# A change to a kernel

A Trainium2 kernel in raw Bass. Each change is traced through the code before it is run; then its result is given, and at the end why.

## The inputs

From the reference program:

~~~python
D_MODEL = 2048
BATCH = 1
SEQ = 256
DEPTH = 1
ATTN_WIDTH = D_MODEL // 2
ATTN_HEAD_DIM = 128
N_ATTN_HEADS = ATTN_WIDTH // ATTN_HEAD_DIM
SSM_WIDTH = D_MODEL - ATTN_WIDTH
SSM_HEAD_DIM = 64
N_SSM_HEADS = SSM_WIDTH // SSM_HEAD_DIM
N_SSM_GROUPS = 2
SSM_HEADS_PER_GROUP = N_SSM_HEADS // N_SSM_GROUPS
D_STATE = 128
SSM_CONV = 4
SSM_CHUNK = 256
SSM_CONV_CH = SSM_WIDTH + 2 * N_SSM_GROUPS * D_STATE
MOBA_BLOCK = 256
MOBA_TOPK = 3
MOBA_Q_CHUNK = 32
REL_BUCKETS = 32
REL_MAX_DIST = 128
FFN_DIM = 5632
FFN_CONV = 3
IN_COLS = 3 * ATTN_WIDTH + 2 * SSM_WIDTH + 2 * N_SSM_GROUPS * D_STATE + N_SSM_HEADS
EPS = 1e-6
GRID_W = 64
MEM_LEN = 256
NA_HEADS = 8
NA_HEAD_DIM = 128
NA_WIDTH = NA_HEADS * NA_HEAD_DIM
NA_ROWS_MAX = 8
NA_COLS = 16
MLA_HEADS = 8
MLA_Q_RANK = 512
MLA_KV_RANK = 256
MLA_NOPE_DIM = 128
MLA_ROPE_DIM = 64
MLA_V_DIM = 128
MLA_QK_DIM = MLA_NOPE_DIM + MLA_ROPE_DIM
MLA_WIDTH = MLA_HEADS * MLA_V_DIM
ROPE_THETA = 10000.0
Q_BLOCK = 128
X_HEADS = 4
def setup_inputs(seed=0):
    out = dict(first_inputs(seed))
    for name, value in second_inputs(seed + 1).items():
        if name != "x":
            out[name + "_2"] = value
    return out
def setup_inputs(seed=0):
    import zlib
    import numpy as np
    out = dict(_drawn_inputs(seed))
    spreads = {}
    factors = {'norm_mix_g': 2.761,
     'conv_ssm_b': 8.0,
     'd_skip': 4.111,
     'ssm_norm_g': 3.47,
     'norm_ffn_g': 3.278,
     'conv_ffn_b': 8.0,
     'ln_mix_2': 2.926,
     'q_norm_2': 8.0,
     'kv_norm_2': 4.916,
     'na_out_norm_2': 5.122,
     'mla_out_norm_2': 5.479,
     'ln_mem_2': 8.0,
     'mem_norm_2': 8.0,
     'ln_ffn_2': 5.037,
     'final_norm_2': 2.789}
    for name, (base, spread) in spreads.items():
        noise = np.random.default_rng([zlib.crc32(name.encode()), seed]).standard_normal(out[name].shape)
        drawn = base * np.exp(spread * noise) if base else spread * noise
        out[name] = __import__('jax').numpy.asarray(drawn.astype(out[name].dtype))
    for name, factor in factors.items():
        out[name] = (out[name] * factor).astype(out[name].dtype)
    return out
~~~

## The kernel

This version passes the check below. Parts that the changes do not touch are left out, as marked.

~~~python
from contextlib import ExitStack
import numpy as np
import concourse.bass as bass
from concourse import mybir
F32 = mybir.dt.float32
F32R = mybir.dt.float32r
I32 = mybir.dt.int32
ALU = mybir.AluOpType
ACT = mybir.ActivationFunctionType
AX_X = mybir.AxisListType.X
P = 128
D = 2048
S = 256
# ... lines 14 to 16 left out
MASKED = -3.0e38
# ... lines 18 to 21 left out
HD = 128
NH = 8
XH = 4
STATE_HEADS = 16
# ... lines 26 to 32 stand in the diff
for _name, _n in STREAM:
    T0[_name] = _t
# ... lines 35 to 41 stand in the diff
for _name, _n in GROUPS:
    G0[_name] = _g
# ... lines 44 to 46 left out
VEC = [("c", 16), ("b_ada", 96), ("mix_g", 16), ("attn_g", 8), ("ssm_g", 8), ("cs_w", 48),
# ... lines 48 to 54 left out
NVEC = _v
# ... lines 56 to 81 left out
NORM_GROUPS = dict(NORMS)
AL_XO = _a
def al_before(name):
    if name == "xo":
        return AL0["lnffn"]
    return AL0[name] + (4 if name == "lnffn" else 0)
def tmp_at(first):
# ... lines 89 to 95 stand in the diff
            return ctx.enter_context(nc.sbuf_tensor(name, shape, dt))
        def sem(name):
            return ctx.enter_context(nc.semaphore(name))
# ... lines 99 to 101 left out
        res = sb("res", [P, 16, S])
        a_hi = sb("a_hi", [P, 16, S], F32R)
        a_lo = sb("a_lo", [P, 16, S], F32R)
        arena = sb("arena", [P, 15 * 1024])
        work = sb("work", [P, 4096])
        rstd = sb("rstd", [P, 3 * S])
        vec = sb("vec", [P, NVEC])
        con = sb("con", [P, NCONST])
# ... lines 110 to 115 stand in the diff
            return arena[:, a:a + chunks * S].rearrange("p (c t) -> p c t", t=S)
        hidden = arena[:, 0:FC * S].rearrange("p (c t) -> p c t", t=S)
        ada_acc = arena[:, 11264:13312]
        ada_ring = arena[:, 13312:15360].rearrange("p (s n) -> p s n", s=2)
        q_r, k_r = region(0), region(1)
        v_r = arena[:, 4096:6144].rearrange("p (t n) -> p t n", t=2)
        xs_r, z_r, bc_r = region(3), region(4), region(5, 4)
        xtok = arena[:, 2048:4096].rearrange("p (t n) -> p t n", t=2)
        ckv_r, qn_r, kn_r = region(3), region(4), region(5)
# ... lines 125 to 130 stand in the diff
        logit = work[:, 1024:2048].rearrange("p (r n) -> p r n", r=2)
        prob = work[:, 2048:3072].rearrange("p (r n) -> p r n", r=2)
        probT = work[:, 3072:4096].rearrange("p (r n) -> p r n", r=2)
        conv = work[:, 0:2048].rearrange("p (r c t) -> p r c t", r=2, t=S)
        decay = work[:, 0:768].rearrange("p (r n) -> p r n", r=2)
        mix_m = work[:, 768:1536].rearrange("p (r n) -> p r n", r=2)
# ... lines 137 to 143 stand in the diff
        half_used = sem("half_used")
        evac = [sem("evac0"), sem("evac1")]
        evac_b = sem("evac_b")
        ones_ready = sem("ones_ready")
        ada_used, ada_summed, mod_ready = sem("ada_used"), sem("ada_summed"), sem("mod_ready")
        dve_step = sem("dve_step")
        sq_ready, sq_used, sum_done = sem("sq_ready"), sem("sq_used"), sem("sum_done")
        tmp_ready, ah_ready, al_ready = sem("tmp_ready"), sem("ah_ready"), sem("al_ready")
        res_ready = sem("res_ready")
        hid_ready, hs_ready, hl_ready = sem("hid_ready"), sem("hs_ready"), sem("hl_ready")
        silu_ready = sem("silu_ready")
        scr_stored, rel_landed = sem("scr_stored"), sem("rel_landed")
        rel_ps, rel_row = sem("rel_ps"), sem("rel_row")
# ... lines 157 to 163 stand in the diff
                                                sem("o_ready"), sem("o_evac"))
        c_ready = sem("c_ready")
        dt_exp, dt_done = sem("dt_exp"), sem("dt_done")
        xt_ready, xt_copied, gram_ready, gram_masked = (sem("xt_ready"), sem("xt_copied"),
                                                        sem("gram_ready"), sem("gram_masked"))
        seg_ready, seg_summed, decay_ready, m_ready, y_ready, y_done = (
            sem("seg_ready"), sem("seg_summed"), sem("decay_ready"), sem("m_ready"),
            sem("y_ready"), sem("y_done"))
# ... lines 172 to 178 left out
        def acc(G):
            return ps[:, 2 * (G % 2):2 * (G % 2) + 2, :].rearrange("p b (c t) -> p (b c) t", t=S)
        def acc_tok(G):
# ... lines 182 to 187 stand in the diff
            def stream_tile(t, slot, first=False):
# ... lines 189 to 215 stand in the diff
                    stream_tile(g * 4 + (93 + s), (93 + s) % 4)
            for t in range(93 + 4 * turns, TILES):
                stream_tile(t, t % 4)
            for q in range(4):
                sp.wait_ge(out_ready, q + 1)
# ... lines 221 to 236 left out
        def _(act):
            def hi(h, base):
                n = base if h is None else h + base
                tile_slot = (base // 2) % 4
                count = 16 * (base // 8 + 1)
                act.wait_ge(raw_landed[tile_slot], count if h is None else h * 2 + count)
                if h is not None or base >= SLOTS:
                    act.wait_ge(half_used, n - SLOTS + 1)
                act.copy(w_hi[:, base % 4],
                         raw[:, tile_slot, (base % 2) * HALF:(base % 2 + 1) * HALF]).then_inc(hi_ready, 1)
            def his(base, n, h=None):
                for i in range(n):
                    hi(h, base + i)
            def squares(name, source, ready):
                for q, (_, c, n, _, _) in enumerate(quads_of(NORM_GROUPS[name])):
                    ready(q)
                    k = SQ0[name] + q
                    if k >= 2:
                        act.wait_ge(sq_used, k - 1)
                    act.activation(sq[:, k % 2, 0:n * S].rearrange("p (c t) -> p c t", t=S), source(c, n),
                                   ACT.Square).then_inc(sq_ready, 1)
# ... lines 258 to 273 left out
            def evac_copy(G, dst):
                act.copy(dst, acc(G)).then_inc(evac[G % 2], 1)
# ... lines 276 to 296 stand in the diff
                    act.wait_ge(spill[G % 2], 16 * (G // 2))
# ... lines 298 to 316 stand in the diff
                group_done(H0["win"] + 8 * g)
# ... lines 318 to 329 left out
                elif g - 1 in (8, 9):
                    j = g - 1 - 8
                    act.activation(z_r[:, 4 * j:4 * j + 4, :], acc(G), ACT.Silu).then_inc(evac[G % 2], 1)
                else:
                    act.wait_ge(evac[G % 2], G // 2 + 1)
# ... lines 335 to 341 stand in the diff
                    for qt in range(2):
                        src = bass.AP(rel_dram.tensor, h * P * REL + S - 1 - P * qt, [[REL - 1, P], [1, S]])
                        act.dma_start(slot[:, qt * S:(qt + 1) * S], src).then_inc(bias_landed[u % 2], 16)
                else:
                    for qt in range(2):
                        for a in range(2):
                            off = (7 * h + 3 - 2 * qt - a) * GRID * NA_W + GRID - 1
                            src = bass.AP(rpb_dram.tensor, off,
                                          [[NA_W - 1, GRID], [GRID * NA_W, 4], [1, GRID]])
# ... lines 351 to 357 stand in the diff
                def exp(u):
                    act.wait_ge(max_ready, u + 1)
                    src = logit[:, u % 2, :] if biased else ps[:, 4 + u % 2, :]
                    for qt in range(2):
                        ins = act.activation(prob[:, u % 2, qt * S:(qt + 1) * S], src[:, qt * S:(qt + 1) * S],
                                             ACT.Exp, bias=small[:, 4 * (u % 2) + qt:4 * (u % 2) + qt + 1],
                                             scale=1.0 if biased else scale,
# ... lines 365 to 368 left out
                def copies(u):
                    act.wait_ge(pt_ready, u + 1)
                    act.copy(probT[:, u % 2, :], ps[:, 6 + u % 2, :]).then_inc(pt_copied, 1)
# ... lines 372 to 405 stand in the diff
                return q_r[:, c:c + n, :] if c < 8 else z_r[:, c - 8:c - 8 + n, :]
            def residual_ready(name):
                def wait(q):
# ... lines 409 to 412 left out
                    else:
# ... lines 414 to 420 stand in the diff
            his(H0["up"], 4)
            norm("ffn", lambda c, n: res[:, c:c + n, :], residual_ready("wout"), H0["up"])
            his(H0["up"] + 4, 4)
            def ffn_silu(par, G, i=None):
                act.wait_ge(evac[G % 2], G // 2 + 1 if i is None else i + (G // 2 + 1))
# ... lines 426 to 441 left out
            def down(name):
# ... lines 443 to 452 left out
                for n in range(2, 22):
                    act.wait_ge(half_used, base + 4 * (n - 1))
# ... lines 455 to 457 left out
            his(H0["win2"], 4)
# ... lines 459 to 487 stand in the diff
            issued = 4
            for i, (used, dst) in enumerate(dsts):
# ... lines 490 to 497 left out
                else:
                    if i == 2:
                        act.wait_ge(tmp_ready, tmp_at(al_before("qkv")) + 2)
                    act.copy(dst, acc(G)).then_inc(evac[G % 2], 1)
# ... lines 502 to 516 stand in the diff
                act.dma_start(vx_r[:, :, 512 * j:512 * j + 512], v_dram[j].rearrange("p (t n) -> p t n", t=2))\
                   .then_inc(reload_done, 16)
# ... lines 519 to 561 left out
        def _(pe):
            def wait_half(n):
                pe.wait_ge(hi_ready, n)
                pe.wait_ge(lo_ready, n)
            def half_T(slot, out4, c0, first, last, chunks=4, inc=True):
                for k in range(2):
                    for f in range(chunks):
                        w = slice(k * 512 + f * P, k * 512 + (f + 1) * P)
                        o = out4[:, f, :]
                        pe.matmul(o, w_hi[:, slot, w], a_hi[:, c0 + k, :], start=first and k == 0 and f % 2 == 0,
                                  stop=False, skip_group_check=True)
                        pe.matmul(o, w_hi[:, slot, w], a_lo[:, c0 + k, :], start=False, stop=False,
                                  skip_group_check=True)
                        mm = pe.matmul(o, w_lo[:, slot, w], a_hi[:, c0 + k, :], start=False,
                                       stop=last and k == 1, skip_group_check=True)
                mm.then_inc(half_used, 1)
            def half_N(slot, out2, c0, first, last, width=512):
                for k in range(2):
                    for t in range(2):
                        w = slice(k * 512, k * 512 + width)
                        a = slice(t * P, (t + 1) * P)
                        pe.matmul(out2[:, t, 0:width], a_hi[:, c0 + k, a], w_hi[:, slot, w],
                                  start=first and k == 0, stop=False, skip_group_check=True)
                        pe.matmul(out2[:, t, 0:width], a_lo[:, c0 + k, a], w_hi[:, slot, w],
                                  start=False, stop=False, skip_group_check=True)
                        mm = pe.matmul(out2[:, t, 0:width], a_hi[:, c0 + k, a], w_lo[:, slot, w],
                                       start=False, stop=last and k == 1, skip_group_check=True)
                mm.then_inc(half_used, 1)
            def al_quad(k):
                pe.wait_ge(al_ready, k)
            def group(kind, G, h0, al=None, i=None, chunks=4):
                n = G // 2
                pe.wait_ge(evac[G % 2], n if i is None else i + n) if (i is not None or n) else None
                for s in range(8):
                    wait_half(h0 + s + 1 if i is None else i * 16 + (h0 + s + 1))
                    if al is not None and s % 2 == 0:
                        al_quad(al + s // 2 + 1)
                    if kind == "T":
                        half_T((h0 + s) % 4, acc(G), 2 * s, s == 0, s == 7, chunks)
                    else:
                        half_N((h0 + s) % 4, acc_tok(G), 2 * s, s == 0, s == 7)
            def groups(kind, name, a, b, al=None):
                G, h = G0[name], H0[name]
                if al is not None:
                    group(kind, G + a, h + 8 * a, al)
                    a += 1
                if (b - a) // 2 >= 2:
                    n = (b - a) // 2
                    with pe.Fori(0, n) as i:
                        group(kind, G + a, h + 8 * a, i=i)
                        group(kind, G + a + 1, h + 8 * a + 8, i=i)
                    a += 2 * n
                for g in range(a, b):
                    group(kind, G + g, h + 8 * g)
            def sums(name):
                for q, (g, _, n, start, stop) in enumerate(quads_of(NORM_GROUPS[name])):
                    k = SQ0[name] + q
                    pe.wait_ge(sq_ready, k + 1)
                    for j in range(n):
                        mm = pe.matmul(ps[:, 4 + g // 2, (g % 2) * S:(g % 2) * S + S], ones[:, :],
# ... lines 622 to 624 left out
            def ada_sum(s):
# ... lines 626 to 628 left out
                for c in range(16):
                    mm = pe.matmul(ps[:, 7, c:c + 1], ada_acc[:, c * P:(c + 1) * P], ones[:, 0:1],
                                   start=True, stop=True, skip_group_check=True)
                mm.then_inc(ada_summed, 1)
            ident = const("ident")
# ... lines 634 to 645 stand in the diff
            ada_sum(2)
            groups("N", "win", 4, 6)
            groups("T", "win", 6, 8)
            ada_sum(3)
            groups("T", "win", 8, 11)
# ... lines 651 to 653 left out
            for t in range(2):
                for k in range(16):
# ... lines 656 to 662 left out
                    mm = pe.matmul(o, a_hi[:, k, a], w_lo[:, h % 4, w], start=False, stop=k == 15,
# ... lines 664 to 670 stand in the diff
                    h = u - u0
                    if u >= 2:
                        pe.wait_ge(exp_done, u - 1)
                    for qt in range(2):
                        o = ps[:, 4 + u % 2, qt * S:(qt + 1) * S]
                        a = slice(qt * P, (qt + 1) * P)
                        for c in range(chunks):
                            mm = pe.matmul(o, q_of(h, c)[:, a], k_of(h, c), start=c == 0,
                                           stop=c == chunks - 1 and rope is None, skip_group_check=True)
                        if rope is not None:
                            lo, qr, kr = rope(h)
                            mm = pe.matmul(o, qr[lo:lo + 64, a], kr[lo:lo + 64, :], start=False, stop=True,
                                           skip_group_check=True)
                    mm.then_inc(s_ready, 1)
                def turn(u):
# ... lines 686 to 691 stand in the diff
                                              prob[:, u % 2, qt * S + kt * P:qt * S + (kt + 1) * P], ident)
                    mm.then_inc(pt_ready, 1)
# ... lines 694 to 703 stand in the diff
                                           start=kt == 0, stop=kt == 1, skip_group_check=True)
                    mm.then_inc(o_ready, 1)
                scores(u0)
# ... lines 707 to 731 stand in the diff
                pe.matmul(ps[:, 4 + g, S:S + P], bc_r[:, g, P:S], bc_r[:, 2 + g, P:S], start=True,
                          stop=True, skip_group_check=True).then_inc(gram_ready, 1)
            tri, after = const("tri"), const("after")
            def segment(h):
                pe.wait_ge(seg_ready, h + 1)
# ... lines 737 to 743 stand in the diff
                pe.matmul(o[:, P:S], ones[:, :], r[:, S:S + P], start=False, stop=True,
# ... lines 745 to 747 left out
            def state_out(h):
                pe.wait_ge(m_ready, h + 1)
                c, lo = h // 2, 64 * (h % 2)
                if h == 0:
# ... lines 752 to 758 stand in the diff
                pe.matmul(o[:, P:S], xtok[:, 1, w], m[:, S:S + P], start=False, stop=True,
                          skip_group_check=True).then_inc(y_ready, 1)
            segment(0)
# ... lines 762 to 767 stand in the diff
            groups("T", "wout", 0, 4, al=al_before("mixin"))
            ada_sum(5)
            sums("ffn")
            groups("T", "up", 0, 22, al=al_before("ffn"))
            def down(name, hs0):
# ... lines 773 to 794 left out
            sums("fin")
# ... lines 796 to 803 stand in the diff
                G = G0["uq"] + g
                pe.wait_ge(evac[G % 2], G // 2)
# ... lines 806 to 822 left out
            pe.wait_ge(evac[(G + 1) % 2], (G + 1) // 2)
            for j, c in enumerate([0, 1, 2, 3, 6]):
                if j:
                    pe.wait_ge(rot_done, j)
# ... lines 827 to 833 stand in the diff
            pe.wait_ge(o_evac, 24)
            groups("T", "wout2", 0, 4, al=al_before("mixin2"))
            sums("lnmem")
            groups("T", "xq", 0, 4, al=al_before("lnmem"))
# ... lines 838 to 841 left out
            attention("x", lambda h, c: qx_r[:, 4 * h + c, :], lambda h, c: kx_r[:, 4 * h + c, :], vx_r,
                      chunks=4)
            pe.wait_ge(o_evac, 28)
            groups("T", "xo", 0, 4, al=al_before("xo"))
            sums("lnffn")
            groups("T", "gu", 0, 22, al=al_before("lnffn"))
# ... lines 848 to 851 left out
        def _(dve):
            steps = [0]
            def link(ins):
                steps[0] += 1
                ins.then_inc(dve_step, 1)
# ... lines 857 to 860 left out
            def ada_unit(u):
                s, k4 = u // 4, u % 4
                if k4 == 0 and s:
                    dve.wait_ge(ada_summed, s)
                for i in range(8):
                    n = 8 * u + i
                    dve.wait_ge(ada_landed[i % 2], 16 * (n // 2 + 1))
                    k, part = 4 * k4 + i // 2, i % 2
                    a = ada_acc[:, part * 1024:(part + 1) * 1024]
                    ck = small[:, 16 + k:17 + k]
                    if k == 0:
                        ins = dve.tensor_scalar(a, ada_ring[:, i % 2], ck, None, ALU.mult)
                    else:
                        dve.wait_ge(ada_used, n - 1)
                        ins = dve.scalar_tensor_tensor(out=a, in0=ada_ring[:, i % 2], scalar=ck, in1=a,
                                                       op0=ALU.mult, op1=ALU.add)
                    ins.then_inc(ada_used, 1)
# ... lines 878 to 980 left out
            def convolve(dst, src, w, b, taps, signal, extra=None):
# ... lines 982 to 984 left out
                for shift in range(1, taps):
                    settle(extra)
                    for c in range(4):
                        ins = dve.scalar_tensor_tensor(out=dst[:, c, shift:S], in0=src[:, c, 0:S - shift],
# ... lines 989 to 1000 left out
            def attention(kind, scale):
# ... lines 1002 to 1037 left out
                front(u0)
                for u in range(u0, u0 + n):
# ... lines 1040 to 1053 stand in the diff
            for u in range(8):
# ... lines 1055 to 1073 left out
            for t in range(2):
                ins = dve.tensor_tensor(dts[:, 0, 16 * t:16 * t + 16], acc_tok(G)[:, t, 0:16],
# ... lines 1076 to 1121 left out
            def mixing(h):
# ... lines 1123 to 1125 left out
                for t, (a, b) in enumerate([(0, S), (S, S + P)]):
                    ins = dve.scalar_tensor_tensor(out=mix_m[:, h % 2, a:b], in0=decay[:, h % 2, a:b],
                                                   scalar=dts[:, 10, 16 * t + h:16 * t + h + 1],
                                                   in1=gram[:, h // 8, a:b], op0=ALU.mult, op1=ALU.mult)
                ins.then_inc(m_ready, 1)
            def gate_y(c):
# ... lines 1132 to 1138 stand in the diff
            seg(1)
            for h in range(STATE_HEADS):
# ... lines 1141 to 1149 left out
            residual_groups("wout", gate=2, between=lambda g: ada_unit(20 + g))
# ... lines 1151 to 1182 left out
            down("down", 0, gate=5)
# ... lines 1184 to 1192 stand in the diff
            for j, c in enumerate([0, 1, 2, 3, 6]):
# ... lines 1194 to 1196 left out
                link(dve.tensor_tensor(ckv_r[:, c, :], ckv_r[:, c, :], const("cos"), ALU.mult))
# ... lines 1198 to 1204 stand in the diff
                 lambda c: col("na_g", c) if c < 8 else col("mla_g", c - 8))
# ... lines 1206 to 1234 left out
def _tiles(w, cols=512, chunks=4):
    k, n = w.shape
    w = w.reshape(k // (P * chunks), chunks, P, n // cols, cols)
    return w.transpose(3, 0, 2, 1, 4).reshape(-1, P, chunks * cols)
# ... lines 1239 to 1243 left out
    both = np.stack([gate.reshape(k, -1, 256), value.reshape(k, -1, 256)], axis=2)
# ... lines 1245 to 1250 left out
    after = (p[:, None] > p[None, :]).astype(np.float32)
# ... lines 1252 to 1270 left out
    onehot = np.zeros((32, 512), np.float32)
    onehot[bucket, np.arange(S)] = 1.0
    return consts, onehot
def _layout(a):
    w_in = a["w_in"][0]
# ... lines 1276 to 1278 left out
    rope = w_in2[:, 3840:3904]
    w_in2 = np.concatenate([w_in2[:, 0:3840], rope, rope, rope, rope], axis=1)
    uq = a["w_uq_2"][0].reshape(512, NH, 192)
    uq = np.concatenate([uq[:, :, 0:128].reshape(512, -1), uq[:, :, 128:].reshape(512, -1)], axis=1)
    ukv = a["w_ukv_2"][0].reshape(256, NH, 256)
    ukv = np.concatenate([ukv[:, :, 0:128].reshape(256, -1), ukv[:, :, 128:].reshape(256, -1)], axis=1)
# ... lines 1285 to 1291 stand in the diff
        _down_tiles(a["w_down_2"][0])])
# ... lines 1293 to 1308 left out
    vecs = np.concatenate([parts[n] for n, _ in VEC], axis=1)
    assert vecs.shape == (P, NVEC)
    turned = lambda x: x[0].T.reshape(16, P, S).transpose(1, 0, 2)
    consts, onehot = _constants()
# ... lines 1313 to 1315 left out
def kernel(**inputs):
# ... lines 1317 to 1322 left out
    out = nc.dram_tensor("out", [P, 16, S], F32, kind="ExternalOutput").ap()
# ... lines 1324 to 1329 stand in the diff
    return got.transpose(1, 0, 2).reshape(D, S).T.reshape(1, S, D)
~~~

## The check

Each version is built for the chip and then run in the instruction-level simulator with its race detector on. The run must end, and the outputs must be finite and agree with the reference within bounds. A version can fail by a data race, a semaphore race, a deadlock, NaN or inf, wrong values, a read of memory that it has not written, or a refusal by the build. The simulator fills memory that was never written with NaN and refuses most reads of bytes that still belong to an earlier tile.

## Change 1, to the kernel above

~~~diff
--- before.py
+++ after.py
@@ -26,7 +26,7 @@
 REL = 512
 NA_W = 127
 GRID = 64
-STREAM = [("xk", 16), ("xv", 16), ("win", 44), ("dt", 1), ("wout", 16), ("up", 88), ("down", 44),
+STREAM = [("xk", 16), ("win", 44), ("dt", 1), ("xv", 16), ("wout", 16), ("up", 88), ("down", 44),
           ("win2", 32), ("uq", 3), ("ukv", 2), ("wout2", 16), ("xq", 16), ("xo", 16), ("gu", 88),
           ("down2", 44)]
 T0, _t = {}, 0
@@ -35,7 +35,7 @@
     _t += _n
 TILES = _t
 H0 = {k: 2 * v for k, v in T0.items()}
-GROUPS = [("xk", 4), ("xv", 4), ("win", 11), ("dt", 1), ("wout", 4), ("up", 22), ("down", 2),
+GROUPS = [("xk", 4), ("win", 11), ("dt", 1), ("xv", 4), ("wout", 4), ("up", 22), ("down", 2),
           ("win2", 8), ("uq", 3), ("ukv", 4), ("wout2", 4), ("xq", 4), ("xo", 4), ("gu", 22),
           ("down2", 2)]
 G0, _g = {}, 0
@@ -89,7 +89,7 @@
     return first if first < al_before("lnffn") else first - 4
 HEADS = {"moba": 0, "na": 8, "mla": 16, "x": 24}
 def block_program(nc, stream, ada, xT, memT, vecs, consts, onehot, relb, rpb, out, rel_dram,
-                  rpb_dram, k_dram, v_dram):
+                  rpb_dram, k_dram, v_dram, mh_dram, ml_dram):
     ctx = ExitStack()
     with ctx:
         def sb(name, shape, dt=F32):
@@ -110,6 +110,7 @@
         ones = sb("ones", [P, P])
         mod = sb("mod", [P, 6, 16])
         small = sb("small", [P, 64])
+        stage_v = sb("stage_v", [P, 1024])
         dts = sb("dts", [P, 12, 32])
         def region(r, chunks=8, at=0):
             a = r * 2048 + at * S
@@ -125,6 +126,8 @@
         v2_r = arena[:, 12288:14336].rearrange("p (t n) -> p t n", t=2)
         qx_r, kx_r = region(0, 16), region(2, 16)
         vx_r = arena[:, 8192:12288].rearrange("p (t n) -> p t n", t=2)
+        tab_hot, tab_rel = arena[0:32, 6144:6656], arena[0:32, 6656:6664]
+        tab_row, tab_rpb = arena[0:8, 6784:6784 + REL], arena[0:56, 7296:7296 + P]
         sq = work[:, 0:2048].rearrange("p (r n) -> p r n", r=2)
         tmp = work[:, 2048:4096].rearrange("p (r n) -> p r n", r=2)
         bias = work[:, 0:1024].rearrange("p (r n) -> p r n", r=2)
@@ -137,7 +140,8 @@
         seg_in = work[:, 1536:2304].rearrange("p (r n) -> p r n", r=2)
         gram = work[:, 2304:3072].rearrange("p (g n) -> p g n", g=2)
         ps = ctx.enter_context(nc.psum_tensor("ps", [P, 8, 512], F32))
-        s_const, s_vec, s_res, s_mem = sem("s_const"), sem("s_vec"), sem("s_res"), sem("s_mem")
+        s_const, s_vec, s_res = sem("s_const"), sem("s_vec"), sem("s_res")
+        s_mem = [sem(f"s_mem{q}") for q in range(4)]
         raw_landed = [sem(f"raw_landed{i}") for i in range(RAW)]
         ada_landed = [sem(f"ada_landed{i}") for i in range(2)]
         hi_ready, lo_ready = sem("hi_ready"), sem("lo_ready")
@@ -157,7 +161,8 @@
         rpb_zero, rpb_in = sem("rpb_zero"), sem("rpb_in")
         bias_landed = [sem("bias_landed0"), sem("bias_landed1")]
         spill = [sem("spill0"), sem("spill1")]
-        reload_done = sem("reload_done")
+        spill_v, reload_done = sem("spill_v"), sem("reload_done")
+        mem_stored, mem_back = sem("mem_stored"), sem("mem_back")
         s_ready, max_ready, exp_done, p_ready = (sem("s_ready"), sem("max_ready"),
                                                  sem("exp_done"), sem("p_ready"))
         pt_ready, pt_copied, o_ready, o_evac = (sem("pt_ready"), sem("pt_copied"),
@@ -182,6 +187,12 @@
             return ps[:, 2 * (G % 2):2 * (G % 2) + 2, :]
         def acc_b(c):
             return ps[:, 4 + 2 * c:6 + 2 * c, :].rearrange("p b (c t) -> p (b c) t", t=S)
+        def head_out(u, chunks):
+            if chunks == 1:
+                return ps[:, 6 + u % 2:7 + u % 2, 0:S]
+            return acc(u)[:, 0:chunks, :]
+        def head_state(c):
+            return ps[:, 4 + c % 2, 0:S]
         block = ctx.enter_context(nc.Block())
         @block.sync
         def _(sp):
@@ -189,27 +200,41 @@
                 if not first:
                     sp.wait_ge(lo_ready, t * 2 - 2 * RAW + 2)
                 sp.dma_start(raw[:, slot], stream[t]).then_inc(raw_landed[slot], 16)
-            def ada_unit(u, first=False):
-                for i in range(8):
+            def ada_rows(u, pair, first=False):
+                for i in (2 * pair, 2 * pair + 1):
                     if not (first and i < 2):
                         sp.wait_ge(ada_used, u * 8 + (i - 1))
                     sp.dma_start(ada_ring[:, i % 2], ada[u * 8 + i]).then_inc(ada_landed[i % 2], 16)
-            sp.dma_start(res[:, :, :], xT).then_inc(s_res, 16)
-            sp.dma_start(vec[:, :], vecs).then_inc(s_vec, 16)
-            sp.dma_start(region(0, 16), memT).then_inc(s_mem, 16)
+            for q in range(4):
+                sp.dma_start(region(0, 16)[:, 4 * q:4 * q + 4, :], memT[:, 4 * q:4 * q + 4, :])\
+                  .then_inc(s_mem[q], 16)
+                if q == 1:
+                    sp.dma_start(vec[:, :], vecs).then_inc(s_vec, 16)
             for t in range(4):
                 stream_tile(t, t, True)
-            ada_unit(0, True)
-            with sp.Fori(1, 19) as g:
+            sp.dma_start(res[:, :, :], xT).then_inc(s_res, 16)
+            for u in range(2):
+                for pair in range(4):
+                    ada_rows(u, pair, u == 0)
+            with sp.Fori(1, 4) as g:
                 for s in range(4):
                     stream_tile(g * 4 + s, s)
-                ada_unit(g)
-            stream_tile(76, 0)
-            ada_unit(19)
+                    for pair in range(2):
+                        ada_rows(g * 2 + s // 2, 2 * (s % 2) + pair)
+            with sp.Fori(4, 15) as g:
+                for s in range(4):
+                    stream_tile(g * 4 + s, s)
+                    ada_rows(g + 4, s)
+            stream_tile(60, 0)
+            for pair in range(4):
+                ada_rows(19, pair)
+            with sp.Fori(0, 4) as g:
+                for s in range(4):
+                    stream_tile(g * 4 + (61 + s), (61 + s) % 4)
             with sp.Fori(0, 4) as g:
                 for s in range(4):
                     stream_tile(g * 4 + (77 + s), (77 + s) % 4)
-                ada_unit(g + 20)
+                    ada_rows(g + 20, s)
             turns = (TILES - 93) // 4
             with sp.Fori(0, turns) as g:
                 for s in range(4):
@@ -276,21 +301,23 @@
             def group_done(halves):
                 act.wait_ge(half_used, halves)
             act.dma_start(con[:, :], consts).then_inc(s_const, 16)
-            act.dma_start(work[0:32, 2048:2560], onehot).then_inc(rel_landed, 16)
-            act.dma_start(work[0:32, 2560:2568], relb).then_inc(rel_landed, 16)
+            act.dma_start(tab_hot, onehot).then_inc(rel_landed, 16)
+            act.dma_start(tab_rel, relb).then_inc(rel_landed, 16)
             act.wait_ge(rpb_zero, 1)
-            act.dma_start(work[0:56, 3328 + 48:3328 + 79], rpb).then_inc(rpb_in, 16)
+            act.dma_start(tab_rpb[:, 48:79], rpb).then_inc(rpb_in, 16)
             act.wait_ge(s_vec, 16)
             act.activation(small[:, 16:32], col("c", 0, 16), ACT.Silu).then_inc(c_ready, 1)
             his(0, 4)
-            act.wait_ge(s_mem, 16)
-            squares("mem", lambda c, n: region(0, 16)[:, c:c + n, :], lambda q: None)
+            squares("mem", lambda c, n: region(0, 16)[:, c:c + n, :], lambda q: act.wait_ge(s_mem[q], 16))
             act.wait_ge(rel_row, 1)
-            act.dma_start(rel_dram, work[0:8, 2568:2568 + REL].unsqueeze(1).broadcast_to([8, P, REL])).then_inc(scr_stored, 16)
+            act.dma_start(rel_dram, tab_row.unsqueeze(1).broadcast_to([8, P, REL])).then_inc(scr_stored, 16)
             act.wait_ge(rpb_in, 16)
-            act.dma_start(rpb_dram, work[0:56, 3328:3328 + NA_W].unsqueeze(1).broadcast_to([56, GRID, NA_W])).then_inc(scr_stored, 16)
+            act.dma_start(rpb_dram, tab_rpb[:, 0:NA_W].unsqueeze(1).broadcast_to([56, GRID, NA_W])).then_inc(scr_stored, 16)
             split_high(0, [(c, n) for _, c, n, _, _ in quads_of(NORM_GROUPS["mem"])], 0)
             his(4, 4)
+            act.wait_ge(al_ready, 4)
+            act.dma_start(mh_dram, a_hi[:, :, :].bitcast(F32)).then_inc(mem_stored, 16)
+            act.dma_start(ml_dram, a_lo[:, :, :].bitcast(F32)).then_inc(mem_stored, 16)
             stage = [arena[:, 4096:5120], arena[:, 5120:6144]]
             def spill_group(G, dst):
                 if G >= 2:
@@ -298,19 +325,21 @@
                 act.copy(stage[G % 2], acc_tok(G).rearrange("p b n -> p (b n)")).then_inc(evac[G % 2], 1)
                 act.wait_ge(evac[G % 2], G // 2 + 1)
                 act.dma_start(dst, stage[G % 2]).then_inc(spill[G % 2], 16)
-            for G in range(1, 8):
+            for G in range(1, 4):
                 his(8 * G, 4)
                 group_done(8 * G)
-                spill_group(G - 1, k_dram[G - 1] if G - 1 < 4 else v_dram[G - 5])
+                spill_group(G - 1, k_dram[G - 1])
                 his(8 * G + 4, 4)
             his(H0["win"], 4)
             group_done(H0["win"])
-            spill_group(7, v_dram[3])
+            spill_group(3, k_dram[3])
             act.wait_ge(s_res, 16)
+            act.wait_ge(mem_stored, 32)
             norm("mix", lambda c, n: res[:, c:c + n, :], lambda q: None, H0["win"])
             his(H0["win"] + 4, 4)
-            act.wait_ge(spill[0], 64)
-            act.wait_ge(spill[1], 64)
+            act.wait_ge(scr_stored, 32)
+            act.wait_ge(spill[0], 32)
+            act.wait_ge(spill[1], 32)
             for g in range(1, 12):
                 last = g == 11
                 his(H0["win"] + 8 * g, 2 if last else 4)
@@ -335,7 +364,19 @@
                     act.activation(bc_r[:, :, :], conv[:, 0], ACT.Silu).then_inc(silu_ready, 1)
                 if not last:
                     his(H0["win"] + 8 * g + 4, 4)
-            his(H0["wout"], 2)
+            his(H0["xv"], 4)
+            def xv_group_out(j):
+                G = G0["xv"] + j
+                group_done(H0["xv"] + 8 * j + 8)
+                if j:
+                    act.wait_ge(spill_v, 16 * j)
+                act.copy(stage_v[:, :], acc_tok(G).rearrange("p b n -> p (b n)")).then_inc(evac[G % 2], 1)
+                act.wait_ge(evac[G % 2], G // 2 + 1)
+                act.dma_start(v_dram[j], stage_v[:, :]).then_inc(spill_v, 16)
+            def xv_step(n):
+                if n >= 9 and n % 8 == 1:
+                    xv_group_out(n // 8 - 1)
+                hi(None, H0["xv"] + n + 4)
             def load_bias(u, kind, h):
                 slot = bias[:, u % 2, :]
                 if kind == "moba":
@@ -351,7 +392,7 @@
                             dst = slot[a * GRID:(a + 1) * GRID, qt * S:(qt + 1) * S]
                             act.dma_start(dst.rearrange("p (r c) -> p r c", c=GRID), src)\
                                .then_inc(bias_landed[u % 2], 16)
-            def attention(kind, dst, scale, chunks=1):
+            def attention(kind, dst, scale, chunks=1, beside=None):
                 u0 = HEADS[kind]
                 n = XH if kind == "x" else NH
                 biased = kind in ("moba", "na")
@@ -372,34 +413,40 @@
                 def output(u):
                     act.wait_ge(o_ready, u + 1)
                     h = u - u0
-                    act.copy(dst[:, h * chunks:(h + 1) * chunks, :],
-                             ps[:, 2 * (u % 2):2 * (u % 2) + 2, :].rearrange("p b (c t) -> p (b c) t", t=S)
-                             [:, 0:chunks, :]).then_inc(o_evac, 1)
+                    act.copy(dst[:, h * chunks:(h + 1) * chunks, :], head_out(u, chunks)).then_inc(o_evac, 1)
                 exp(u0)
                 for u in range(u0, u0 + n):
                     if u + 1 < u0 + n:
                         exp(u + 1)
+                    if beside is not None:
+                        beside(2 * (u - u0))
                     copies(u)
+                    if beside is not None:
+                        beside(2 * (u - u0) + 1)
                     if u > u0:
                         output(u - 1)
                 output(u0 + n - 1)
-            act.wait_ge(scr_stored, 32)
             act.wait_ge(silu_ready, 3)
             load_bias(0, "moba", 0)
             load_bias(1, "moba", 1)
-            attention("moba", q_r, HD ** -0.5)
+            act.wait_ge(half_used, H0["xv"])
+            act.dma_start(a_hi[:, :, :].bitcast(F32), mh_dram).then_inc(mem_back, 16)
+            act.dma_start(a_lo[:, :, :].bitcast(F32), ml_dram).then_inc(mem_back, 16)
+            attention("moba", q_r, HD ** -0.5, beside=xv_step)
             act.wait_ge(dt_done, 1)
             act.activation(dts[:, 2, :], dts[:, 1, :], ACT.Exp)
             act.activation(dts[:, 3, 0:16], col("alog", 0, 16), ACT.Exp).then_inc(dt_exp, 1)
             for tt in range(2):
                 for hf in range(2):
                     act.wait_ge(xt_ready, 2 * tt + hf + 1)
-                    act.copy(xtok[:, tt, hf * 512:(hf + 1) * 512], ps[:, 2 * tt + hf, :]).then_inc(xt_copied, 1)
+                    act.copy(xtok[:, tt, hf * 512:(hf + 1) * 512], ps[:, 4 + 2 * tt + hf, :]).then_inc(xt_copied, 1)
             for h in range(STATE_HEADS):
                 act.wait_ge(seg_summed, h + 1)
                 if h >= 2:
                     act.wait_ge(m_ready, h - 1)
                 act.activation(decay[:, h % 2, :], ps[:, 6 + h % 2, 0:384], ACT.Exp).then_inc(decay_ready, 1)
+                xv_step(16 + h)
+            xv_group_out(3)
             def mixin_ready(q):
                 act.wait_ge(y_done, 8)
             def mixin_source(c, n):
@@ -414,7 +461,6 @@
                         G = G0[name] + q
                         act.wait_ge(evac[G % 2], G // 2 + 1)
                 return wait
-            his(H0["wout"] + 2, 2)
             norm("mixin", mixin_source, mixin_ready, H0["wout"])
             his(H0["wout"] + 4, 4)
             his(H0["wout"] + 8, 24)
@@ -459,29 +505,36 @@
             norm("fin", lambda c, n: res[:, c:c + n, :], residual_ready("down"), 0)
             norm("lnmix", lambda c, n: res[:, c:c + n, :], residual_ready("fin"), H0["win2"])
             his(H0["win2"] + 4, 4)
-            for g in range(1, 9):
-                if g < 8:
-                    his(H0["win2"] + 8 * g, 4)
-                else:
-                    his(H0["uq"], 2)
+            for g in range(1, 7):
+                his(H0["win2"] + 8 * g, 4)
                 group_done(H0["win2"] + 8 * g)
                 G = G0["win2"] + g - 1
                 if g - 1 < 4:
                     evac_copy(G, region(0, 16)[:, 4 * (g - 1):4 * g, :])
-                elif g - 1 < 6:
+                else:
                     j = g - 1 - 4
                     act.copy(v_r[:, :, 512 * j:512 * j + 512], acc_tok(G)).then_inc(evac[G % 2], 1)
-                elif g - 1 == 6:
-                    evac_copy(G, ckv_r[:, 0:4, :])
-                else:
-                    act.copy(ckv_r[:, 4:7, :], acc(G)[:, 0:3, :]).then_inc(evac[G % 2], 1)
-                if g < 8:
+                if g < 6:
                     his(H0["win2"] + 8 * g + 4, 4)
+            def win2_step(n):
+                if n == 9:
+                    group_done(H0["win2"] + 56)
+                    evac_copy(G0["win2"] + 6, ckv_r[:, 0:4, :])
+                hi(None, H0["win2"] + 48 + n + 4)
+            act.wait_ge(al_ready, al_before("lnmix") + 4)
+            load_bias(8, "na", 0)
+            load_bias(9, "na", 1)
+            attention("na", q_r, HD ** -0.5, beside=win2_step)
+            G = G0["win2"] + 7
+            group_done(H0["win2"] + 64)
+            act.copy(ckv_r[:, 4:7, :], acc(G)[:, 0:3, :]).then_inc(evac[G % 2], 1)
+            act.wait_ge(exp_done, 16)
+            act.wait_ge(pt_copied, 16)
+            act.wait_ge(o_evac, 16)
             def ckv_ready(q):
                 G = G0["win2"] + 6 + q
                 act.wait_ge(evac[G % 2], G // 2 + 1)
             norm("qkv", lambda c, n: ckv_r[:, c:c + n, :], ckv_ready, H0["uq"])
-            his(H0["uq"] + 2, 2)
             lat = H0["uq"]
             dsts = [(2, qn_r[:, 0:4, :]), (4, qn_r[:, 4:8, :]), (6, ckv_r[:, 0:4, :]),
                     (7, kn_r[:, 0:4, :]), (8, kn_r[:, 4:8, :]), (9, 0), (10, 1)]
@@ -502,15 +555,12 @@
             if issued < 14:
                 his(lat + issued, 14 - issued)
             act.wait_ge(al_ready, al_before("qkv") + 2)
-            load_bias(8, "na", 0)
-            load_bias(9, "na", 1)
-            attention("na", q_r, HD ** -0.5)
             attention("mla", qn_r, 192 ** -0.5)
             def mixin2_source(c, n):
                 return q_r[:, c:c + n, :] if c < 8 else qn_r[:, c - 8:c - 8 + n, :]
             norm("mixin2", mixin2_source, lambda q: act.wait_ge(o_evac, 16 if q < 2 else 24), H0["wout2"])
             act.wait_ge(al_ready, al_before("mixin2") + 4)
-            act.wait_ge(spill[0], 64)
+            act.wait_ge(spill_v, 64)
             for j in range(4):
                 act.dma_start(kx_r[:, 4 * j:4 * j + 4, :], k_dram[j].rearrange("p (c t) -> p c t", t=S))\
                    .then_inc(reload_done, 16)
@@ -634,12 +684,12 @@
             pe.wait_ge(ones_ready, 1)
             pe.wait_ge(s_const, 16)
             pe.wait_ge(rel_landed, 32)
-            pe.matmul(ps[0:8, 5, 0:S], work[0:32, 2560:2568], work[0:32, 2048:2048 + S],
+            pe.matmul(ps[0:8, 5, 0:S], tab_rel, tab_hot[:, 0:S],
                       start=True, stop=True).then_inc(rel_ps, 1)
             sums("mem")
-            groups("T", "xk", 0, 4, al=0)
+            groups("T", "xk", 0, 2, al=0)
             ada_sum(0)
-            groups("N", "xv", 0, 4)
+            groups("T", "xk", 2, 4)
             ada_sum(1)
             sums("mix")
             groups("T", "win", 0, 4, al=al_before("mix"))
@@ -664,7 +714,7 @@
                                    skip_group_check=True)
             mm.then_inc(half_used, 2)
             ada_sum(4)
-            def attention(kind, q_of, k_of, v, chunks=1, rope=None):
+            def attention(kind, q_of, k_of, v, chunks=1, rope=None, beside=None):
                 u0 = HEADS[kind]
                 n = XH if kind == "x" else NH
                 def scores(u):
@@ -686,6 +736,7 @@
                     pe.wait_ge(p_ready, u + 1)
                     if u >= 2:
                         pe.wait_ge(pt_copied, u - 1)
+                        pe.wait_ge(o_evac, u - 1)
                     for kt in range(2):
                         for qt in range(2):
                             mm = pe.transpose(ps[:, 6 + u % 2, kt * S + qt * P:kt * S + (qt + 1) * P],
@@ -694,10 +745,8 @@
                 def values(u):
                     h = u - u0
                     pe.wait_ge(pt_copied, u + 1)
-                    if u >= 2:
-                        pe.wait_ge(o_evac, u - 1)
                     for c in range(chunks):
-                        o = ps[:, 2 * (u % 2) + c // 2, (c % 2) * S:(c % 2) * S + S]
+                        o = head_out(u, chunks)[:, c, :]
                         for kt in range(2):
                             w = slice((h * chunks + c) * P, (h * chunks + c + 1) * P)
                             mm = pe.matmul(o, v[:, kt, w], probT[:, u % 2, kt * S:(kt + 1) * S],
@@ -707,25 +756,36 @@
                 for u in range(u0, u0 + n):
                     if u + 1 < u0 + n:
                         scores(u + 1)
+                    if beside is not None:
+                        beside(2 * (u - u0))
                     turn(u)
+                    if beside is not None:
+                        beside(2 * (u - u0) + 1)
                     if u > u0:
                         values(u - 1)
                 values(u0 + n - 1)
             for g in range(4, 6):
                 G = G0["win"] + g
                 pe.wait_ge(evac[G % 2], G // 2 + 1)
-            G = G0["dt"]
-            pe.wait_ge(evac[G % 2], G // 2 + 1)
-            attention("moba", lambda h, c: q_r[:, h, :], lambda h, c: k_r[:, h, :], v_r)
+            def xv_half(n):
+                G, s = G0["xv"] + n // 8, n % 8
+                if s == 0:
+                    pe.wait_ge(evac[G % 2], G // 2)
+                if n == 0:
+                    pe.wait_ge(mem_back, 32)
+                wait_half(H0["xv"] + n + 1)
+                half_N((H0["xv"] + n) % 4, acc_tok(G), 2 * s, s == 0, s == 7)
+            attention("moba", lambda h, c: q_r[:, h, :], lambda h, c: k_r[:, h, :], v_r, beside=xv_half)
             pe.wait_ge(silu_ready, 3)
+            pe.wait_ge(exp_done, 8)
             pe.wait_ge(o_evac, 8)
             for t in range(2):
                 for hf in range(2):
                     for c in range(4):
-                        mm = pe.transpose(ps[:, 2 * t + hf, c * P:(c + 1) * P],
+                        mm = pe.transpose(ps[:, 4 + 2 * t + hf, c * P:(c + 1) * P],
                                           xs_r[:, 4 * hf + c, t * P:(t + 1) * P], ident)
                     mm.then_inc(xt_ready, 1)
-            pe.wait_ge(exp_done, 8)
+            pe.wait_ge(xt_copied, 2)
             for g in range(2):
                 pe.matmul(ps[:, 4 + g, 0:S], bc_r[:, g, 0:P], bc_r[:, 2 + g, :], start=True, stop=True,
                           skip_group_check=True)
@@ -737,7 +797,7 @@
                 if h >= 2:
                     pe.wait_ge(decay_ready, h - 1)
                 else:
-                    pe.wait_ge(pt_copied, 7 + h)
+                    pe.wait_ge(xt_copied, 3 + h)
                 o = ps[:, 6 + h % 2, :]
                 r = seg_in[:, h % 2, :]
                 pe.matmul(o[:, 0:S], after, r[:, 0:S], start=True, stop=False, skip_group_check=True)
@@ -752,7 +812,7 @@
                     pe.wait_ge(xt_copied, 4)
                 if h % 2 == 0 and c >= 2:
                     pe.wait_ge(y_done, c - 1)
-                o = ps[lo:lo + 64, c % 2, 0:S]
+                o = head_state(c)[lo:lo + 64, :]
                 w = slice(h * 64, (h + 1) * 64)
                 m = mix_m[:, h % 2, :]
                 pe.matmul(o, xtok[:, 0, w], m[:, 0:S], start=True, stop=False, skip_group_check=True)
@@ -762,6 +822,7 @@
             for h in range(STATE_HEADS):
                 if h + 1 < STATE_HEADS:
                     segment(h + 1)
+                xv_half(16 + h)
                 state_out(h)
             sums("mixin")
             pe.wait_ge(y_done, 8)
@@ -796,8 +857,18 @@
             sums("lnmix")
             groups("T", "win2", 0, 4, al=al_before("lnmix"))
             groups("N", "win2", 4, 6)
-            group("T", G0["win2"] + 6, H0["win2"] + 48)
-            group("T", G0["win2"] + 7, H0["win2"] + 56, chunks=3)
+            def win2_half(n):
+                g, s = 6 + n // 8, n % 8
+                G = G0["win2"] + g
+                if s == 0:
+                    pe.wait_ge(evac[G % 2], G // 2)
+                wait_half(H0["win2"] + 8 * g + s + 1)
+                half_T((H0["win2"] + 8 * g + s) % 4, acc(G), 2 * s, s == 0, s == 7, 4 if g == 6 else 3)
+            for g in range(4, 6):
+                G = G0["win2"] + g
+                pe.wait_ge(evac[G % 2], G // 2 + 1)
+            attention("na", lambda h, c: q_r[:, h, :], lambda h, c: k_r[:, h, :], v_r, beside=win2_half)
+            pe.wait_ge(exp_done, 16)
             sums("qkv")
             a0, lat = al_before("qkv"), H0["uq"]
             for g in range(3):
@@ -827,7 +898,6 @@
                 pe.matmul(ps[:, 5, 0:S], const("rot"), ckv_r[:, c, :], start=True, stop=True,
                           skip_group_check=True).then_inc(rot_ready, 1)
             pe.wait_ge(rot_done, 5)
-            attention("na", lambda h, c: q_r[:, h, :], lambda h, c: k_r[:, h, :], v_r)
             attention("mla", lambda h, c: qn_r[:, h, :], lambda h, c: kn_r[:, h, :], v2_r,
                       rope=lambda h: (64 * (h % 2), ckv_r[:, h // 2, :], ckv_r[:, 6, :]))
             sums("mixin2")
@@ -1040,14 +1110,14 @@
                     if u + 1 < u0 + n:
                         front(u + 1)
                     back(u)
-            dve.memset(work[0:56, 3328:3328 + P], 0.0).then_inc(rpb_zero, 1)
-            link(dve.memset(work[0:8, 2568 + S:2568 + REL], MASKED))
+            dve.memset(tab_rpb, 0.0).then_inc(rpb_zero, 1)
+            link(dve.memset(tab_row[:, S:REL], MASKED))
             dve.wait_ge(rel_ps, 1)
             settle()
-            dve.tensor_copy(work[0:8, 2568:2568 + S], ps[0:8, 5, 0:S]).then_inc(rel_row, 1)
+            dve.tensor_copy(tab_row[:, 0:S], ps[0:8, 5, 0:S]).then_inc(rel_row, 1)
             dve.wait_ge(s_vec, 16)
-            dve.wait_ge(s_mem, 16)
-            dve.wait_ge(scr_stored, 32)
+            for q in range(4):
+                dve.wait_ge(s_mem[q], 16)
             memory = region(0, 16)
             norm("mem", lambda c: memory[:, c, :], lambda c: col("mem_g", c))
             dve.wait_ge(c_ready, 1)
@@ -1132,7 +1202,7 @@
                 dve.wait_ge(y_ready, 2 * c + 2)
                 o = work[:, 3072 + (c % 2) * S:3072 + (c % 2 + 1) * S]
                 link(dve.scalar_tensor_tensor(out=o, in0=xs_r[:, c, :], scalar=col("dskip", c),
-                                              in1=ps[:, c % 2, 0:S], op0=ALU.mult, op1=ALU.add))
+                                              in1=head_state(c), op0=ALU.mult, op1=ALU.add))
                 settle()
                 dve.tensor_tensor(z_r[:, c, :], o, z_r[:, c, :], ALU.mult).then_inc(y_done, 1)
             seg(0)
@@ -1184,9 +1254,11 @@
             norm_in_place("fin", lambda c: col("fin_g", c), res_ready)
             dve.wait_ge(res_ready, 4)
             norm("lnmix", lambda c: res[:, c, :], lambda c: col("lnmix_g", c))
+            attention("na", HD ** -0.5)
             for q in range(2):
                 G = G0["win2"] + 6 + q
                 dve.wait_ge(evac[G % 2], G // 2 + 1)
+            dve.wait_ge(o_evac, 16)
             norm("qkv", lambda c: ckv_r[:, c, :], lambda c: col("q_g", c) if c < 4 else col("kv_g", c - 4))
             G = G0["uq"] + 2
             dve.wait_ge(evac[G % 2], G // 2 + 1)
@@ -1198,7 +1270,6 @@
                 settle()
                 dve.tensor_tensor(ckv_r[:, c, :], ckv_r[:, c, :], o, ALU.add).then_inc(rot_done, 1)
                 dve.wait_ge(rot_done, j + 1)
-            attention("na", HD ** -0.5)
             attention("mla", 192 ** -0.5)
             dve.wait_ge(o_evac, 24)
             norm("mixin2", lambda c: q_r[:, c, :] if c < 8 else qn_r[:, c - 8, :],
@@ -1285,7 +1356,7 @@
     ukv = _tiles(ukv, 512, 2).reshape(2, 2, P, HALF).transpose(0, 2, 1, 3).reshape(2, P, TILE)
     up = a["w_up"][0]
     stream = np.concatenate([
-        _tiles(a["w_xk_2"][0]), _tiles(a["w_xv_2"][0]), _tiles(w_in[:, 0:5632]), dt[None],
+        _tiles(a["w_xk_2"][0]), _tiles(w_in[:, 0:5632]), dt[None], _tiles(a["w_xv_2"][0]),
         _tiles(a["w_out"][0]), _tiles(_pairs(up[:, :FF], up[:, FF:])), _down_tiles(a["w_down"][0]),
         _tiles(w_in2), _tiles(uq), ukv, _tiles(a["w_out_2"][0]), _tiles(a["w_xq_2"][0]),
         _tiles(a["w_xo_2"][0]), _tiles(_pairs(a["w_gate_2"][0], a["w_up_2"][0])),
@@ -1324,6 +1395,7 @@
     scratch = [nc.dram_tensor(n, s, F32).ap() for n, s in
                [("rel_rows", [8, P, REL]), ("rpb_rows", [56, GRID, NA_W]), ("k_spill", [4, P, 1024]),
                 ("v_spill", [4, P, 1024])]]
+    scratch += [nc.dram_tensor(n, [P, 16, S], F32).ap() for n in ("mem_high", "mem_low")]
     block_program(nc, *args, out, *scratch)
     r = _run(nc, [arrays], core_ids=[0])
     got = r.results[0]["out"]
~~~

### Trace

1. Hunks in order.
- STREAM, GROUPS: xv moves behind dt. T0: win 16, dt 60, xv 61, wout 77. H0: win 32, dt 120, xv 122, wout 154. G0: win 4, dt 15, xv 16, wout 20.
- New DRAM `mh_dram`, `ml_dram`; new SBUF `stage_v`, 4 KiB; tables move to arena 6144..7424.
- `s_mem` becomes four semaphores; `spill_v`, `mem_stored`, `mem_back` are new.
- `head_out`: bank 6+u%2 for one chunk; `head_state`: bank 4+c%2.
- SP: loads and ada rows reordered.
- ACT: stores a_hi/a_lo, spills 4 groups, reloads a_hi/a_lo, runs `xv_step` and `win2_step` beside attention; na moves before "qkv".
- PE: `xv_half`, `win2_half`; the `o_evac` wait moves to `turn`; the wait on the dt evacuation goes; xs transposes go to banks 4..7.
- DVE: table names, four `s_mem` waits, `scr_stored` wait removed, `head_state`, na moved.
- Host: stream order, scratch tensors.

2. Are the new DMA operands legal? The declarations are `a_hi = sb("a_hi", [P, 16, S], F32R)` and `nc.dram_tensor(n, [P, 16, S], F32)`. All four DMAs issue from ACT. The Trainium skill (DMA: Bandwidth & Descriptors) states that a cast needs the GpSimd queue and that a float32r destination always casts. The reload writes `a_hi[:, :, :].bitcast(F32)`, so both operands are float32 as written and no cast is asked for. On a float32-viewed write feeding a float32r matmul operand, the Trainium skill does not say; the printed lines give no refusal.

3. Does the SP stream cover every tile? Tiles 0..3, then 4..15, 16..59, 60, 61..76, 77..92, 93 onward: complete. Ada units: 0, 1; g=1..3 gives `g * 2 + s // 2` = 2..7, pairs 0,1 then 2,3; g+4 gives 8..18; 19; 20..23. `first and i < 2` skips the wait only for rows 0 and 1. Row 2 waits `ada_used` 1.

4. Can ada pacing block the stream? DVE unit 4s waits `ada_summed` s. Units 0..3 end after tile 7. PE's `ada_sum(0)` follows xk groups 0..1, tiles 0..7. SP issues tile 8, then row 32 (waits 31, met by unit 3), row 33 (32), row 34 needs 33, so unit 4 started, so `ada_sum(0)`: reachable. `ada_sum(1)` needs unit 7, issued after tile 15, and PE needs only tiles up to 15 before it. `ada_sum(2)` follows win 0..3 (tiles 16..31); unit 12 has g=8, tile 32, and its blocking rows come after that tile. `ada_sum(3)` follows win group 7, tile 47; unit 16 has g=12, tile 48. Aligned. Unit 19 follows tile 60; unit 20 follows tile 77, long after `ada_sum(4)`. The DVE's order of units lies in lines left out.

5. Store of a_hi/a_lo. `act.wait_ge(al_ready, 4)` follows the mem split; a_lo quads are done and each derives from a_hi. PE only reads them meanwhile. The next writer is norm "mix", behind `act.wait_ge(mem_stored, 32)`; DVE's low part follows ACT's signals. Waits are at the full 32 of two DMAs.

6. Reload. Last readers of the mix a_hi are the dt matmuls, ending in `mm.then_inc(half_used, 2)`, which brings 120 to 122. `act.wait_ge(half_used, H0["xv"])` is 122. PE reads after `pe.wait_ge(mem_back, 32)` at n=0. The next overwrite, norm "mixin", follows `xv_group_out(3)` with `group_done(122+32)` = 154, all xv halves. Ordered both ways.

7. Weight halves. `his(H0["xv"], 4)` gives 122..125; half 125 waits `half_used` 122, the dt group, independent of attention. `xv_step(n)` gives 126+n, n=0..31, up to 157 = wout+3, replacing the removed `his` calls (2 and 2). Step n waits `half_used` 123+n, that is PE's `xv_half(n)`, which needs `hi_ready` 123+n, given at step n−4. No cycle there.

8. Attention interleave. PE order, u=0: scores 0, scores 1, half 0, turn 0, half 1; u=1: scores 2, half 2, turn 1, half 3, values 0. ACT: exp 0, exp 1, step 0, copies 0, step 1, exp 2, step 2, copies 1, step 3, output 0. Each ACT wait on PE names an earlier PE item of the same position. PE turn 2 waits `o_evac` 1; output 0 needs values 0, already issued before turn 2. `xv_half(8)` (G=17) waits `evac[1]` 8, the dt group G=15. `xv_half(16)` (G=18) waits `evac[0]` 9, group 16, copied at step 9. n=24 waits `evac[1]` 9, copied at step 17. Out j=0,1,2 at n=9,17,25 with `group_done` 130, 138, 146, met by halves 7, 15, 23.

9. Banks 6/7 shared by transposes and outputs. values(u) writes bank 6+u%2 after `pt_copied` u+1; turn(u+2) waits `o_evac` u+1. ACT's copies(u+1) reads the other bank. Each values group opens with `start=kt == 0`. For "x", values(u) into `acc(u)` loses its own wait, yet turn(u) waited `o_evac` u−1 earlier on PE. `xv_half(0)` writes banks 0,1 behind `evac[0]` 8, group 14; the dt result sits in banks 2,3 until step 8's wait covers it.

10. State section. Transposes into banks 4..7 follow `exp_done` 8 and `o_evac` 8; DVE's logit reads of banks 4,5 precede `max_ready`, which exp waits on. Gram writes banks 4,5 after `xt_copied` 2; segments 0,1 write 6,7 after `xt_copied` 3, 4. `head_state` reuses banks 4,5 while DVE evacuates gram: `state_out` waits `m_ready` h+1, and mixing reads `gram` in SBUF. Whether both gram evacuations precede mixing(0) is in lines left out; bank 5 is first written at h=2. `y_done` c−1 guards reuse. `sums("mixin")` follows squares behind `y_done` 8. In the loop ACT step 16+h needs half 16+h, which PE issues before `state_out(h)`; segment h+2 needs decay h, given before that step.

11. Tables. Arena 6144..7424 is clear of `stage` (4096..6144) and of memory (0..4096); ranges 6144..6664, 6784..7296, 7296..7424 are disjoint. It is xs_r, first written after `act.wait_ge(scr_stored, 32)`; PE's table read precedes `rel_row`. Spill counts: groups 0,2 and 1,3 give 32 each. `stage_v` reuse waits `spill_v` 16·j with one DMA in flight; the reload waits 64. The DVE wait removed guarded `work`, which the tables have left.

12. na beside win2. Halves: loop g=6 gives +48..+51, steps give +52..+67 = uq+3, matching the removed 2 and 2. G0["win2"]=48: group 54 waits `evac[0]` 27 (group 52), copied out at step 9 after +56; group 55 waits `evac[1]` 27. a_hi stays lnmix until "qkv", behind `group_done(+64)`. Bias loads over `sq` follow `al_ready` lnmix+4; "qkv" squares over bias and logit follow `exp_done` 16; tmp over prob and probT follows `o_evac` 16 on DVE. `sums("qkv")` follows `exp_done` 16. ckv_r is region 3, apart from q, k, v. Head numbers stay in order 8..15, 16..23.

13. Weighing. No printed line gives a fault. Open points are the float32 view in step 2 and the gram evacuation in step 10. The riskiest new access is the reload over a_hi/a_lo, closed by `act.wait_ge(half_used, H0["xv"])` and `pe.wait_ge(mem_back, 32)`. The forecast is a pass.

Verdict before the run: it passes the check (chance of passing: 62 in 100).

### Result

The version passed the check.

## Why change 1 passed

A near version failed with a data race:

~~~text
PsumBankConflict: PSUM bank conflict (core 0): PE WRITE(ps) and the earlier DVE READ(ps) both use PSUM bank 4, partitions 0-31, and nothing orders them: the earlier instruction is DVE instruction #378 and engine PE is only synchronized with DVE instructions through #375.
[cut]
~~~

From that version to this one:

~~~diff
--- before.py
+++ after.py
@@ -193,5 +193,5 @@
             return acc(u)[:, 0:chunks, :]
         def head_state(c):
-            return ps[:, 4, (c % 2) * S:(c % 2) * S + S]
+            return ps[:, 4 + c % 2, 0:S]
         block = ctx.enter_context(nc.Block())
         @block.sync
~~~

The tight place is `head_state(c)`. PE writes it in `state_out` (c = h // 2) and DVE reads it in `gate_y(c)`. Inside the loop over heads, the printed PE wait on `gate_y`'s own increment is `pe.wait_ge(y_done, c - 1)` for c ≥ 2. It covers `gate_y(0)` to `gate_y(c-2)` and leaves `gate_y(c-1)` free to run.

`return ps[:, 4 + c % 2, 0:S]` makes that wait sufficient: chunks c and c−1 lie in different banks, and c−2, the last user of the same bank, is finished. The kernel before the change alternated the same way with `c % 2`.

The near version placed both chunks in bank 4, at columns `(c % 2) * S`. The Trainium skill (PSUM — Partial Sum Buffer) states that two engines on one bank and 32-partition quadrant collide even at disjoint columns, and that the chip then reports an error and can return wrong data. The message agrees: a PE write and DVE read #378 on bank 4, partitions 0-31, with PE synchronized only through #375. The message does not name the pair. The one differing line has only these two printed users and the conflict is on partitions 0-31, so it is a `state_out` matmul of an even head (`lo` 0) against the `scalar_tensor_tensor` of `gate_y` for the previous chunk. On a chip: not run.

The trace in hindsight. Step 10 decided it: "`y_done` c−1 guards reuse" holds because the banks alternate. The step used that fact without stating that the guard depends on it, and step 13 ranked the a_hi/a_lo reload as riskier. The pass settles, for the build and simulator only, the `bitcast(F32)` DMA of step 2 and the gram evacuation order of step 10. Resting on left-out lines, among others: step 4 (DVE's order of ada units), step 5 (the low split following ACT), step 7 (`SLOTS` taken as 4), step 10 (gram evacuation) and step 11 (the first write of xs_r).

To carry over. When a PSUM double buffer is moved, check that the slot being written and the slot still being read by another engine lie in different banks or quadrants. A wait that lags one slot, such as `y_done` c−1, does not protect two column halves of one bank.
